# A change to a kernel

A Trainium2 kernel in raw Bass. Each change is traced through the code before it is run; then its result is given, and at the end why.

## The inputs

From the reference program:

~~~python
D_MODEL = 1024
BATCH = 1
SEQ = 256
DEPTH = 2
CTX_LEN = 256
GRID_W = 64
F_GROUPS = 4
F_GROUP_DIM = D_MODEL // 16
F_WIDTH = F_GROUPS * F_GROUP_DIM
G_HEADS = 4
G_HEAD_DIM = D_MODEL // 16
G_WIDTH = G_HEADS * G_HEAD_DIM
CHUNK = 128
A_HEADS = 8
A_NOPE = D_MODEL // 16
A_ROPE = D_MODEL // 32
A_V = D_MODEL // 16
A_QK = A_NOPE + A_ROPE
A_WIDTH = A_HEADS * A_V
Q_LORA = D_MODEL // 4
KV_LORA = D_MODEL // 8
MIX_WIDTH = F_WIDTH + G_WIDTH + A_WIDTH
IN_WIDTH = 2 * F_WIDTH + 3 * G_WIDTH + Q_LORA + KV_LORA + A_ROPE + A_WIDTH
ROPE_BASE = 10000.0
EPS = 1e-6
Q_BLOCK = 128
DEPTH_2 = 1
HEAD_DIM = 64
N_HEADS = 8
DILATED_GROUPS = ((128, 1), (512, 4), (2048, 16))
N_GROUPS = len(DILATED_GROUPS)
ATTN_WIDTH = N_HEADS * HEAD_DIM
CONV_CHANNELS = 512
CONV_WIDTH = 31
D_FF = -(-8 * D_MODEL // (3 * 256)) * 256
ROPE_THETA = 10000.0
BLOCK = 128
LN_EPS = 1e-5
QKV_COLS = N_GROUPS * 3 * ATTN_WIDTH
IN_COLS = QKV_COLS + 2 * CONV_CHANNELS + 2 * D_MODEL
def setup_inputs(seed=0):
    out = dict(first_inputs(seed))
    for name, value in second_inputs(seed + 1).items():
        if name != "x":
            out[name + "_2"] = value
    return out
def setup_inputs(seed=0):
    import zlib
    import numpy as np
    out = dict(_drawn_inputs(seed))
    spreads = {}
    factors = {'ctx': 5.461,
     'b_mod': 5.493,
     'norm_g': 7.166,
     'g_ln_g': 8.0,
     'g_bs': 8.0,
     'q_a_g': 8.0,
     'w_uq': 2.822,
     'kv_a_g': 8.0,
     'q_norm_g': 8.0,
     'k_norm_g': 8.0,
     'conv_b_2': 200.0,
     'conv_ln_g_2': 130.523,
     'conv_ln_b_2': 200.0,
     'ln1_b_2': 2.76,
     'ln2_b_2': 2.884,
     'conv_w_2': 4.691,
     'w_conv_out_2': 3.876}
    for name, (base, spread) in spreads.items():
        noise = np.random.default_rng([zlib.crc32(name.encode()), seed]).standard_normal(out[name].shape)
        drawn = base * np.exp(spread * noise) if base else spread * noise
        out[name] = __import__('jax').numpy.asarray(drawn.astype(out[name].dtype))
    for name, factor in factors.items():
        out[name] = (out[name] * factor).astype(out[name].dtype)
    return out
~~~

## The kernel

This version passes the check below. Parts that the changes do not touch are left out, as marked.

~~~python
import math
from contextlib import ExitStack
import numpy as np
import concourse.bass as bass
from concourse import mybir
F32 = mybir.dt.float32
F32R = mybir.dt.float32r
I32 = mybir.dt.int32
ALU = mybir.AluOpType
ACT = mybir.ActivationFunctionType
AX = mybir.AxisListType
P = 128
D = 1024
T = 256
TT = 512
KD = D // P
# ... lines 17 to 19 left out
LN_EPS = 1e-5
ALPHA = 2.0 ** 0.25
# ... lines 22 to 58 left out
class Sig:
    def __init__(self, sem, step=1):
        self.sem, self.step, self.n, self.at, self.counting = sem, step, 0, {}, True
    def up(self, key=None):
        self.n += self.step
        if key is not None and self.counting:
            self.at[key] = self.n
        return self.sem, self.step
# ... lines 67 to 69 left out
    def now(self):
        return self.sem, self.n
    def __getitem__(self, key):
        return self.sem, (self.at.get(key, 0) if self.counting else self.at[key])
class Eng:
    def __init__(self, e):
        self.e, self.seen = e, {}
    def wait_ge(self, *points):
        top = {}
        for p in points:
            if p is not None:
                top[p[0].name] = max(top.get(p[0].name, p), p, key=lambda x: x[1])
        for name, (sem, v) in top.items():
            if v > self.seen.get(name, 0):
                self.seen[name] = v
                self.e.wait_ge(sem, v)
class Psum:
    def __init__(self, ps):
        self.ps, self.bank, self.freed = ps, {}, {}
# ... lines 89 to 91 left out
    def take(self, key, n=1, hold=False, at=None):
        free = [i for i in (range(9 - n) if at is None else (at,)) if not any(j in self.held for j in range(i, i + n))]
        if not free:
            raise RuntimeError("no PSUM bank is free")
        i = min(free, key=lambda i: (max(self.age[i:i + n]), i))
        self.clock += 1
        self.bank[key] = i
        out = []
        for j in range(i, i + n):
            if self.holder[j] is not None:
                out += self.freed.get(self.holder[j], [])
            self.holder[j], self.age[j] = key, self.clock
            if hold:
                self.held.add(j)
        return out
    def drop(self, key, n=1):
# ... lines 108 to 111 left out
    def give(self, key, *points):
        self.freed[key] = points
    def ap(self, key, n=512, at=0, parts=slice(0, P)):
        b = self.bank.get(key, 0)
        return self.ps[parts, b * 512 + at:b * 512 + at + n]
class Weights:
    def __init__(self, K):
        self.K, self.plan, self.splits, self.rank, self.of, self.given, self.given_raw = K, [], [], [], {}, {}, {}
# ... lines 120 to 122 left out
    def take(self, key, desc, n, split):
        c = self.pos
        self.pos += 1
        if c == len(self.plan):
            self.plan.append((desc, n, split))
            self.rank.append(len(self.splits))
            self.of[key] = c
            if split:
                self.splits.append(c)
        return c
# ... lines 133 to 135 left out
    def hi(self, c):
        s = self.rank[c] % NHL
        return self.K.whi[:, s * CH:s * CH + self.plan[c][1]]
    def lo(self, c):
# ... lines 140 to 152 left out
def geometry(K):
    G = []
    for l in range(2):
# ... lines 156 to 178 left out
        g.V = area(4 * 512).rearrange("p (t n) -> p t n", t=4)
# ... lines 180 to 182 left out
        g.K = area(8 * TT).rearrange("p (h n) -> p h n", h=8)
# ... lines 184 to 195 left out
        G.append(g)
# ... lines 197 to 205 left out
    g.rot = g.P2
# ... lines 207 to 212 left out
    G.append(g)
    return G
XC = slice(256, 512)
# ... lines 216 to 228 left out
    for nm, m, a, b in places:
# ... lines 230 to 232 left out
BESIDE = (halves(*(("agate", m, 2 * m, 2 * m + 1) for m in range(4)), ("ggate", 0, 9, 11), ("gu", 0, 13, 15), ("ggate", 1, 17, 19), ("gu", 1, 21, 23), ("gws", 0, 25, 25)),
          halves(*(("agate", m, 2 * m, 2 * m + 1) for m in range(4)), ("gu", 1, 9, 11), ("gws", 0, 12, 12)))
def fills(i):
    return FILL[i:i + 1] if i < 16 else FILL[16 + (0, 2, 3, 5)[i - 16]:16 + (2, 3, 5, 6)[i - 16]]
def taps_of(n, m):
# ... lines 238 to 244 stand in the diff
        if not split:
            pe.wait_ge(W.landed(c))
            return c, W.raw(c), None
        pe.wait_ge(LO[W.rank[c]])
        return c, W.hi(c), W.lo(c)
    def lin(key, wname, l, cols, kk, xh, xl, N, xw, at=None):
        free = ps.take(key, at=at)
        c, wh, wl = weights(key, (wname, l, tuple(kk), cols), len(kk) * P)
        o = ps.ap(key, N)
        pe.wait_ge(*free)
        for j, k in enumerate(kk):
# ... lines 256 to 263 left out
        W.given[c] = M.now()
    def lin_first(key, wname, l, cols, n, xh, xl, N, xw):
        free = ps.take(key, hold=True)
        c, wh, wl = weights(key, (wname, l, tuple(range(KD)), cols), KD * P)
        o = ps.ap(key, N)
        pe.wait_ge(*free)
# ... lines 270 to 276 left out
    def lin_rest(begun, xh, xl, N, xw):
        key, c, wh, wl, n = begun
# ... lines 279 to 286 left out
        W.given[c] = M.now()
        ps.drop(key)
    def lin_wide(key, wname, cols, xw):
        free = ps.take(key)
        c, wh, wl = weights(key, (wname, 0, tuple(range(KD)), cols), KD * P)
        pe.wait_ge(*free)
# ... lines 293 to 298 left out
        W.given[c] = M.now()
    def lin_many(specs, xw):
        got = []
        for key, wname, l, cols, xh, xl, N in specs:
            free = ps.take(key)
            got.append((weights(key, (wname, l, tuple(range(KD)), cols), KD * P), free))
        for k in range(KD):
            b = slice(k * P, (k + 1) * P)
            pe.wait_ge(xw(k))
            for (key, wname, l, cols, xh, xl, N), ((c, wh, wl), free) in zip(specs, got):
                o = ps.ap(key, N)
                pe.wait_ge(*free)
# ... lines 311 to 317 left out
    def lin_tm(key, wname, l, cols, n, xh, xl, tiles, per, xw, side=None, mid=None):
        free = []
        for t in tiles:
            free += ps.take((*key, t))
        for g in range(0, KD, per):
            kk = range(g, min(g + per, KD))
            c, wh, wl = weights((*key, "w", g // per), (wname, l, tuple(kk), cols), len(kk) * n)
            pe.wait_ge(*free)
# ... lines 326 to 344 left out
    def mod_g(l, n, g):
        key = ("mod", l, n)
        if g == 0:
            pe.wait_ge(*ps.take(key, hold=True))
# ... lines 349 to 368 left out
    def mod_t(l, n):
        key = ("modT", l, n)
        pe.wait_ge(A["row", l, n], *ps.take(key))
# ... lines 372 to 374 left out
    def token_sums(key, nt):
        pe.wait_ge(V[(*key, "acc")], *ps.take((*key, "s")))
# ... lines 377 to 379 left out
    def spread(key, n):
        pe.wait_ge(V[(*key, "dg")], *ps.take((*key, "b"), hold=True))
        e.matmul(ps.ap((*key, "b"), n), C("ones"), K.rs[:, 0:n], start=True, stop=True, skip_group_check=True).then_inc(*M.up((*key, "b")))
    def keep(n):
        pe.wait_ge(V["zero"], *ps.take("keep"))
# ... lines 385 to 400 left out
    def first(i, a):
        nm, m = FIRST[i]
        key = (0, nm, m)
        free = ps.take(key, hold=True) if a == 0 else ()
# ... lines 405 to 407 left out
        pe.wait_ge(*free)
# ... lines 409 to 415 left out
        W.given[c] = M.now()
# ... lines 417 to 429 left out
    def layer(l):
# ... lines 431 to 435 left out
        def spec(nm, m, full=False):
            return (l, nm, m), "w_in", l, (OFF[nm] + P * m, P), XH if full else xh, XL if full else xl, TT if full else N
        def inp(nm, m, full=False):
# ... lines 439 to 500 left out
        def spatial():
            c, ws, _ = weights((l, "gws"), ("g_ws", l, (0, 1, 2, 3), (0, 128)), 512, split=False)
            pe.wait_ge(V[l, "gvn"])
            for m in range(2):
                pe.wait_ge(*ps.take((l, "sp", m)))
# ... lines 506 to 512 left out
        def fourier():
            c, wf, _ = weights((l, "fmix"), ("w_fmix", l, (0, 1), (0, 256)), 512, split=False)
            pe.wait_ge(K.c1["cst"])
            for i, nm in enumerate(("c64", "s64")):
                pe.wait_ge(*ps.take((l, "w12", i)))
# ... lines 518 to 524 left out
            for t in tiles:
                pe.wait_ge(*ps.take((l, "vf", t)))
# ... lines 527 to 533 left out
            for m in range(2):
                pe.wait_ge(*ps.take((l, "dft", m)))
# ... lines 536 to 569 left out
        def scores(i):
# ... lines 571 to 573 left out
            pe.wait_ge(*K.heads_done(l, "q", t // 2, t % 2), *K.heads_done(l, "k", 0), *(K.heads_done(l, "k", 1) if t >= 2 else []), *ps.take(key))
            e.matmul(ps.ap(key, n), g.Q[0:96, t % 2, h, :], g.K[0:96, h, 0:n], start=True, stop=True, skip_group_check=True).then_inc(*M.up(key))
        def turned(i):
            nk = 2 if items[i][0] < 2 else 4
            key = (l, "pT", i)
            pe.wait_ge(V[l, "p", i], *ps.take(key))
# ... lines 580 to 583 left out
        def values(i):
# ... lines 585 to 587 left out
            if h == 0:
                pe.wait_ge(*ps.take(key, hold=True))
# ... lines 590 to 635 left out
        if l == 0:
# ... lines 637 to 639 left out
            pe.wait_ge(V["h", 1, "acc"], *ps.take(key))
            for j in range(4):
                e.matmul(ps.ap(key, 1, j), K.acc[:, j * P:(j + 1) * P], C("ones", 0, 1), start=j == 0, stop=False, skip_group_check=True).then_inc(*M.up("acc1"))
            pe.wait_ge(A["xsq", 1, KD - 1])
            for j in range(4):
                i = e.matmul(ps.ap(key, 1, j), K.sq[:, 512 + j * P:512 + (j + 1) * P], C("ones", 0, 1), start=False, stop=j == 3, skip_group_check=True)
# ... lines 646 to 654 left out
    g = K.G[2]
# ... lines 656 to 658 left out
    for m in range(4):
        lin(("cb", m), "w_in_2", 0, (4608 + 512 + P * m, P), range(KD), x2h, x2l, 256, xt)
        lin(("ca", m), "w_in_2", 0, (4608 + P * m, P), range(KD), x2h, x2l, 256, xt)
    late = []
    def heads2():
# ... lines 664 to 670 stand in the diff
    for gi in range(3):
        for w in range(3):
            lin_tm(("qkv", gi, w), "w_in_2", 0, (gi * 1536 + w * 512, 512), 512, x2h, x2l, [0, 1], 2, xt)
            if late:
                heads2()
            if w < 2:
                late.append((gi, w))
# ... lines 678 to 681 left out
    def scores2(i):
        qb, h = ITEMS2[i]
        w = (qb + 1) * P
        pe.wait_ge(A["heads2"], *(x for y in range(2) for x in ps.take(("s2", i + y), 1 + qb, at=2 * y if qb else None)))
        for gi in range(3):
            for y in range(2):
                r = slice(64 * y, 64 * y + 64)
                n = e.matmul(ps.ap(("s2", i + y), w, gi * w), g.Q2[r, gi, h // 2, qb * P:(qb + 1) * P], g.K2[r, gi, h // 2, 0:w], start=True, stop=True, skip_group_check=True)
        n.then_inc(*M.up(("s2", i)))
    def turned2(i):
        qb = ITEMS2[i][0]
        n = 3 * (qb + 1)
        key = ("p2T", i)
        pe.wait_ge(V["p2", i], *ps.take(key, 1 + qb, at=4 if qb else None))
# ... lines 696 to 699 left out
    def values2(i):
        qb, h = ITEMS2[i]
        nb = qb + 1
        key = ("o2", qb)
        if h == 0:
            pe.wait_ge(*ps.take(key, hold=True, at=7 - qb))
# ... lines 706 to 715 left out
    def conv_sums():
        pe.wait_ge(V["cn", "acc"], *ps.take(("cn", "m")))
        e.matmul(ps.ap(("cn", "m"), 256), C("ones"), K.acc[:, 0:256], start=True, stop=True, skip_group_check=True).then_inc(*M.up(("cn", "m")))
    for i in range(20):
# ... lines 720 to 727 left out
        if i == 8:
            token_sums(("cn2",), 2)
        if i == 9:
            spread(("cn2",), 256)
            ps.drop(("cn2", "b"))
        for what, m in fills(i):
            (gate if what == "gate" else conv_out)(m, None if i < 8 or i > 15 else 6 if i < 13 else 7)
    M.mark("attn2")
    for what, m in FILL[22:]:
        conv_out(m)
    for m in range(0, KD, 2):
        c, wh, wl = weights(("ao", m), ("w_attn_out_2", 0, (0, 1, 2, 3), (P * m, 2 * P)), 1024)
        for y in range(2):
            pe.wait_ge(V["o2"], *ps.take(("ao", m + y)))
            o = ps.ap(("ao", m + y), 256)
            for k in range(4):
                b = slice(256 * k + P * y, 256 * k + P * y + P)
                e.matmul(o, wh[:, b], K.oh[:, k, :], start=k == 0, stop=False, skip_group_check=True)
                e.matmul(o, wh[:, b], K.ol[:, k, :], start=False, stop=False, skip_group_check=True)
# ... lines 747 to 763 stand in the diff
        if 0 in ts:
            down_w[f] = weights(("fd", f), ("w_ffn_down_2", 0, (f,), (0, D)), D)
        c, wh, wl = down_w[f]
        pe.wait_ge(V["f", f])
        for t in ts:
            if f == 0:
                pe.wait_ge(*ps.take(("fd", t), 2, hold=True))
# ... lines 771 to 775 left out
        if 1 in ts:
            W.given[c] = M.now()
    down_w = {}
    for f in range(KF):
# ... lines 780 to 785 left out
        if f < 4:
            t, q = f // 2, f % 2
            pe.wait_ge(A["x3", 4 * q + 3], *ps.take(("x3t", f)))
            for j in range(4):
                i = e.transpose(ps.ap(("x3t", f), P, j * P), K.XT[:, 4 * q + j, 256 + t * P:384 + t * P], C("ident"))
            i.then_inc(*M.up(("x3t", f)))
        if 3 <= f < LAST + 3:
            down(f - 3, (0, 1))
    for t in range(2):
# ... lines 795 to 801 stand in the diff
        for j, i in W.ahead(key, n):
            if j < done[0]:
                continue
            done[0] = j + 1
            ac.wait_ge(W.landed(i), W.given.get(W.splits[j - NHL]) if j >= NHL else None)
            e.activation(W.hi(i), W.raw(i), ACT.Copy).then_inc(*HI.up(j))
    def row(l, n, prev):
        ac.wait_ge(M["mod", l, n], M[("modT", *prev)] if prev else None)
        e.activation(K.modrow[0:96, :], ps.ap(("mod", l, n), 512, parts=slice(0, 96)), ACT.Copy).then_inc(*A.up(("row", l, n)))
        ps.give(("mod", l, n), A.now())
    def square(key, src, z, n, *after):
        ac.wait_ge(*after)
        e.activation(K.sq[:, z * 512:z * 512 + n], src, ACT.Square).then_inc(*A.up(key))
    def make_h(l, k):
        for s in range(2):
# ... lines 817 to 819 left out
            e.activation(hh[:, k, c], K.sq[:, z * 256:(z + 1) * 256], ACT.Identity, bias=K.modcol(l, 0, k, s)).then_inc(*A.up(("hh", l, k, s)))
    ac.wait_ge(K.c0["cst"], V["c32z"])
    e.activation(K.c32.rearrange("p (k n) -> p k n", n=32)[:, :, 0:2], C("cvec").rearrange("p (k n) -> p k n", n=2), ACT.Silu).then_inc(*A.up("c32"))
    for k in range(KD):
        ac.wait_ge(K.x_in[k // 2]["x"])
        square(("xsq", 0, k), XT[:, k, :], k % 2, TT, V["xadd", 0, k - 2] if k >= 2 else None)
    row(0, 2, None)
    ac.wait_ge(M["h", 0, "b"])
    e.activation(K.rb[:, :], ps.ap(("h", 0, "b")), ACT.Copy).then_inc(*A.up("rb"))
# ... lines 829 to 850 left out
    def layer(l):
        g = K.G[l]
# ... lines 853 to 855 left out
        def ckv_take():
            key = (l, "ckv", 0)
            ac.wait_ge(M[key], K.c1["cst"], *bar)
            e.activation(g.ckv, ps.ap(key), ACT.Copy, scale=C("kvag", l, 1)).then_inc(*A.up((l, "ckv")))
            ac.wait_ge(M["h", l, "s"])
            e.activation(K.acc[:, :], ps.ap(key), ACT.Square).then_inc(*A.up((l, "ckvsq")))
# ... lines 862 to 868 left out
        def gate(nm, m, dst):
# ... lines 870 to 872 left out
            e.activation(dst, ps.ap(key, N), ACT.Tanh, scale=0.5).then_inc(*A.up(key))
        def fin(m):
# ... lines 875 to 877 left out
            e.activation(g.fi[:, m, cs], ps.ap(key, N), ACT.Copy).then_inc(*A.up(key))
# ... lines 879 to 882 left out
        for m in range(2):
            key = (l, "cq", m)
            ac.wait_ge(M[key], K.c1["cst"], *bar)
            e.activation(g.cq[:, m, :], ps.ap(key, N), ACT.Copy, scale=C("qag", 2 * l + m, 1)).then_inc(*A.up(key))
            e.activation(K.sq[:, m * 512:m * 512 + N], ps.ap(key, N), ACT.Square).then_inc(*A.up((l, "cqsq", m)))
# ... lines 888 to 901 left out
        if l == 1:
            e.activation(K.rs[0:32, 0:256], ps.ap((l, "kf"), 256, parts=slice(0, 32)), ACT.Copy).then_inc(*A.up((l, "kf")))
            ps.give((l, "kf"), A.now())
        for t in tiles:
            key = (l, "gvkr", t)
            e.activation(g.kr[:, t * 32:(t + 1) * 32], ps.ap(key, 32, 256), ACT.Copy).then_inc(*A.up())
            e.activation(g.gv[:, t * 256:(t + 1) * 256], ps.ap(key, 256), ACT.Copy).then_inc(*A.up((l, "gv", t)))
            ps.give(key, A.now())
        if l == 1:
            ac.wait_ge(M[l, "kfT"])
            e.activation(g.kr[:, 0:64], ps.ap((l, "kfT"), 64), ACT.Copy).then_inc(*A.up((l, "krT")))
            ps.give((l, "kfT"), A.now())
        def kn_take(p, x, *free):
            for y in range(2):
                t = 2 * p + y
                Xy = g.X[x][:, y * 768:(y + 1) * 768].rearrange("p (h d) -> p h d", h=8)
                ac.wait_ge(M[l, "kn", t], V[l, "stat"], *free)
                e.activation(Xy[:, :, 0:64], ps.ap((l, "kn", t)).rearrange("p (h d) -> p h d", h=8), ACT.Copy, scale=g.stat[:, 4 + t:5 + t]).then_inc(*A.up((l, "kn", t)))
                ps.give((l, "kn", t), A.now())
        def q_take(p, x, *free):
            for y in range(2):
                t = 2 * p + y
                ac.wait_ge(M[l, "q", t], V[l, "stat"], *free)
                e.activation(g.X[x][:, y * 768:(y + 1) * 768], ps.ap((l, "q", t), 768), ACT.Copy, scale=g.stat[:, t:t + 1]).then_inc(*A.up((l, "q", t)))
                ps.give((l, "q", t), A.now())
        def squares(nm, p, x, z, *after):
            ac.wait_ge(A.now(), *after)
            e.activation(g.scr[z], g.X[x], ACT.Square).then_inc(*A.up((l, "hsq", nm, p)))
        def heads_T(nm, p, x, y, *after):
# ... lines 931 to 933 left out
            e.activation(dst, ps.ap(key, 512, parts=slice(0, 96)).rearrange("p (h n) -> p h n", h=4), ACT.Copy, scale=C("g" + nm, l, 1, 96)).then_inc(*A.up(key))
            ps.give(key, A.now())
        def w12():
            highs((l, "fmix"))
            for i in range(2):
                key = (l, "w12", i)
                ac.wait_ge(M[key])
                e.activation(g.W12[:, i, :, :], ps.ap(key).rearrange("p (k n) -> p k n", k=2), ACT.Copy).then_inc(*A.up(key))
                ps.give(key, A.now())
        def gv_squares():
            ac.wait_ge(V[l, "gvc"])
            e.activation(g.gsq[:, 0:256 * len(tiles)], g.gv[:, tiles[0] * 256:1024], ACT.Square).then_inc(*A.up((l, "gvsq")))
# ... lines 946 to 988 left out
        def mix_highs(m):
            ac.wait_ge(M["hread", l], V[l, "dftg", m], V[l, "spg", m])
            e.activation(hh[:, m, cs], g.fg[:, m, :], ACT.Copy).then_inc(*A.up((l, "mixh", m)))
            e.activation(hh[:, 2 + m, cs], g.ug[:, m, :], ACT.Copy, scale=0.5).then_inc(*A.up((l, "mixh", 2 + m)))
# ... lines 993 to 1000 left out
        def pt(i):
# ... lines 1002 to 1004 left out
            e.activation(g.PT[:, y * 512:y * 512 + nk * P], ps.ap((l, "pT", i), nk * P), ACT.Copy).then_inc(*A.up((l, "pt", i)))
            ps.give((l, "pT", i), A.now())
        def out(t):
            ac.wait_ge(V[l, "og", t], M["hread", l])
            e.activation(hh[:, 4:8, t * P:(t + 1) * P], g.ag[:, :, t * P - x0:(t + 1) * P - x0], ACT.Copy, scale=0.5).then_inc(*A.up((l, "oh", t)))
# ... lines 1010 to 1041 left out
        for m in range(KD):
# ... lines 1043 to 1046 left out
            else:
                ac.wait_ge(M["hread", l])
                e.activation(hh[:, m, 0:256], XT[:, m, 256:512], ACT.Copy).then_inc(*A.up(("x2h", m)))
# ... lines 1050 to 1060 left out
    for m in range(4):
        highs(("cb", m))
        ac.wait_ge(M["cb", m])
        e.activation(g.Gt[:, m, :], ps.ap(("cb", m), 256), ACT.Tanh, scale=0.5).then_inc(*A.up(("cb", m)))
# ... lines 1065 to 1067 left out
    def heads2():
        gi, w = late.pop(0)
        for t in range(2):
            key = ("tT", gi, w, t)
            ac.wait_ge(M[key])
            e.activation((g.Q2, g.K2)[w][:, gi, :, t * P:(t + 1) * P], ps.ap(key).rearrange("p (j n) -> p j n", j=4), ACT.Copy).then_inc(*A.up(("heads2")))
            ps.give(key, A.now())
    for gi in range(3):
        for w in range(3):
# ... lines 1077 to 1082 left out
            else:
                for t in range(2):
                    ac.wait_ge(M["qkv", gi, w])
                    e.activation(g.V2[:, t, gi, :], ps.ap(("qkv", gi, w, t)), ACT.Copy).then_inc(*A.up("v2"))
                    ps.give(("qkv", gi, w, t), A.now())
    def gate(m):
        highs(("gate", m))
        ac.wait_ge(M["gate", m], V["cu", 3])
        e.activation(g.Gt[:, m, :], ps.ap(("gate", m), 256), ACT.Tanh, scale=0.5).then_inc(*A.up(("gate", m)))
        ps.give(("gate", m), A.now())
    def exps2(i):
# ... lines 1094 to 1097 left out
        e.activation(pb, pb, ACT.Exp, bias=g.st2[:, z:z + 1], scale=0.125, accum_out=g.st2[:, 4 + z:5 + z]).then_inc(*A.up(("exp2", i)))
    def pt2(i):
# ... lines 1100 to 1102 left out
        e.activation(g.P2T[:, y * 768:y * 768 + n], ps.ap(("p2T", i), n), ACT.Copy).then_inc(*A.up(("p2t", i)))
        ps.give(("p2T", i), A.now())
    def out2(qb):
        ac.wait_ge(M["o2", qb])
        e.activation(K.oh[:, :, qb * P:(qb + 1) * P], ps.ap(("o2", qb)).rearrange("p (k n) -> p k n", k=4), ACT.Copy).then_inc(*A.up(("o2", qb)))
    def conv_mean():
        ac.wait_ge(M["cn", "m"])
        e.activation(K.mean[:, :], ps.ap(("cn", "m"), 256), ACT.Copy, scale=1.0 / 512).then_inc(*A.up(("cn", "m")))
        ps.give(("cn", "m"), A.now())
    def conv_spread():
        ac.wait_ge(M["cn2", "b"], V["cnc", 3])
        e.activation(K.mean[:, :], ps.ap(("cn2", "b"), 256), ACT.Copy).then_inc(*A.up(("cn2", "b")))
        ps.give(("cn2", "b"), A.now())
    def conv_tanh(m):
        ac.wait_ge(V["cv", m])
        e.activation(g.U[:, m, 0:256], g.CV[:, m, :], ACT.Tanh, scale=0.5).then_inc(*A.up(("cth", m)))
    def conv_high(m):
        ac.wait_ge(V["cs", m])
        e.activation(K.ch[:, m, :], g.CV[:, m, :], ACT.Copy, scale=0.5).then_inc(*A.up(("ch", m)))
    for i in range(20):
# ... lines 1123 to 1128 left out
        if i == 6:
            for k in range(4):
                ac.wait_ge(V["cnc", k])
                e.activation(K.sq[:, k * 256:k * 256 + 256], g.CV[:, k, :], ACT.Square).then_inc(*A.up(("cnsq", k)))
# ... lines 1133 to 1141 left out
        for what, m in fills(i):
            highs((what, m))
            if what == "gate":
                gate(m)
    out2(1)
    for what, m in FILL[22:]:
        highs((what, m))
    for m in range(KD):
        if m % 2 == 0:
# ... lines 1151 to 1168 stand in the diff
    highs(("fg", 0))
    for k in range(KD):
        z = k % 4 * 256
        ac.wait_ge(V["x3t", k])
        e.activation(hh[:, k, 0:256], K.sq[:, z:z + 256], ACT.Identity, bias=C("l1b", k, 1)).then_inc(*A.up(("x3h", k)))
        if k:
            x3(k - 1)
    x3(KD - 1)
    for m in range(KF):
# ... lines 1178 to 1184 left out
        else:
            e.activation(side[:, 0:256], ps.ap(("fg", m), 256, 256), ACT.Copy).then_inc(*A.up(("fgs", m)))
# ... lines 1187 to 1189 left out
        if m:
            ac.wait_ge(M["up", m])
            e.activation(side[:, 256:512], ps.ap(("up", m), 256, 256), ACT.Copy).then_inc(*A.up(("ups", m)))
        ac.wait_ge(V["fu", m], M["fd", m - 8, 1] if m >= 8 else None)
        e.activation(K.fh[:, m % 8, :], K.AF[:, 512 + z:768 + z], ACT.Copy).then_inc(*A.up(("f", m)))
        if m < 4:
            t, q = m // 2, m % 2
            ac.wait_ge(M["x3t", m])
            e.activation(g.x3t[:, t, 512 * q:512 * q + 512], ps.ap(("x3t", m)), ACT.Copy, scale=ALPHA).then_inc(*A.up(("x3t", m)))
            ps.give(("x3t", m), A.now())
        if 3 <= m < LAST + 3:
            highs(("fd", m - 3))
    highs(("fd", LAST))
    for t in range(2):
# ... lines 1204 to 1210 stand in the diff
        for j, i in W.ahead(key, n):
            if j < done[0]:
                continue
            done[0] = j + 1
            dv.wait_ge(HI[j])
            e.tensor_tensor(W.lo(i), W.raw(i), W.hi(i), ALU.subtract).then_inc(*LO.up(j))
            W.given_raw[i] = LO.now()
    def rsqrt(v, u, w):
        dv.wait_ge(V.now())
        e.tensor_scalar(u.bitcast(I32), v.bitcast(I32), -0.5, 1595932665.0, ALU.mult, ALU.add).then_inc(*V.up())
        for i, (a, c) in enumerate(RSQRT):
            dv.wait_ge(V.now())
            e.tensor_tensor(w, u, u, ALU.mult).then_inc(*V.up())
            dv.wait_ge(V.now())
            e.scalar_tensor_tensor(out=w, in0=w, scalar=a, in1=v, op0=ALU.mult, op1=ALU.mult).then_inc(*V.up())
            dv.wait_ge(V.now())
            e.scalar_tensor_tensor(out=v if i == len(RSQRT) - 1 else u, in0=w, scalar=c, in1=u, op0=ALU.add, op1=ALU.mult).then_inc(*V.up())
    def add_up(src, first, key, *after):
        n = src.free_size()
        a = K.acc[:, 0:n]
        dv.wait_ge(V.now(), *after)
        if first:
            e.tensor_copy(a, src).then_inc(*V.up(key))
        else:
            e.tensor_tensor(a, a, src, ALU.add).then_inc(*V.up(key))
    def bias(l, n):
        key = ("modT", l, n)
# ... lines 1238 to 1246 left out
    def rstd(key, nt, nfeat, eps):
# ... lines 1248 to 1251 left out
        rsqrt(v, u, w)
        dv.wait_ge(V.now())
        e.tensor_tensor(K.rs[:, 0:nt * P].rearrange("p (t n) -> p t n", n=P), C("ident").unsqueeze(1).broadcast_to([P, nt, P]), v.unsqueeze(2).broadcast_to([P, nt, P]),
                        ALU.mult).then_inc(*V.up((*key, "dg")))
    def h_tmp(l, k):
        for s in range(2):
            c = slice(256 * s, 256 * s + 256)
            z = (2 * k + s) % 4
            dv.wait_ge(M["h", l, "b"], V["mod", l, 2 + k // 4], V["mod", l, k // 4], V["h", l, k - 2] if k >= 2 else V["h", l, "acc"])
            e.scalar_tensor_tensor(out=K.sq[:, z * 256:(z + 1) * 256], in0=XT[:, k, c], scalar=K.modcol(l, 1, k, s), in1=ps.ap(("h", l, "b"))[:, c],
# ... lines 1262 to 1264 left out
    def h_low(l, k):
        for s in range(2):
# ... lines 1267 to 1269 left out
            e.scalar_tensor_tensor(out=hl[:, k, c], in0=K.sq[:, z * 256:(z + 1) * 256], scalar=K.modcol(l, 0, k, s), in1=hh[:, k, c], op0=ALU.add, op1=ALU.subtract).then_inc(*V.up(("h", l, k)))
# ... lines 1271 to 1283 left out
    def first_tmp(k):
        for s in range(2):
            c = slice(256 * s, 256 * s + 256)
            dv.wait_ge(A["rb"], V["mod", 0, 2 + k // 4])
            e.scalar_tensor_tensor(out=K.htmp[:, k, c], in0=XT[:, k, c], scalar=K.modcol(0, 1, k, s), in1=K.rb[:, c], op0=ALU.mult, op1=ALU.mult).then_inc(*V.up(("tmp", 0, k, s)))
    def first_low(k):
        for s in range(2):
            c = slice(256 * s, 256 * s + 256)
            dv.wait_ge(A["hh", 0, k, s])
            e.scalar_tensor_tensor(out=hl[:, k, c], in0=K.htmp[:, k, c], scalar=K.modcol(0, 0, k, s), in1=hh[:, k, c], op0=ALU.add, op1=ALU.subtract).then_inc(*V.up(("h", 0, k)))
# ... lines 1294 to 1310 left out
    def layer(l):
# ... lines 1312 to 1317 left out
        for nm, m in FIRST if l == 0 else FIRST[:5]:
# ... lines 1319 to 1323 left out
        for i, nm in enumerate(("gqr", "gkr")):
# ... lines 1325 to 1353 left out
        e.tensor_scalar(mu, mu, -1.0 / 64, None, ALU.mult, ALU.bypass).then_inc(*V.up())
# ... lines 1355 to 1587 left out
        for m in range(KD):
            key = (l, "wout", m)
            lows(key, 4 if l == 0 and m == KD - 1 else 3)
            for s in range(2):
# ... lines 1592 to 1595 left out
                e.scalar_tensor_tensor(out=XT[:, m, c], in0=ps.ap(key)[:, 256 * s - x0:256 * s - x0 + 256], scalar=K.modcol(l, 2, m, s), in1=XT[:, m, c], op0=ALU.mult, op1=ALU.add).then_inc(*V.up((l, "res", m)))
# ... lines 1597 to 1600 left out
            if l == 1:
                dv.wait_ge(A["x2h", m], M["hread", l])
                e.tensor_tensor(hl[:, m, 0:256], XT[:, m, 256:512], hh[:, m, 0:256], ALU.subtract).then_inc(*V.up(("x2", m)))
# ... lines 1604 to 1615 left out
    e.tensor_scalar(C("convw"), C("convw"), 0.5, None, ALU.mult, ALU.bypass).then_inc(*V.up())
# ... lines 1617 to 1634 left out
    def turn(gi, w, t):
        key = ("qkv", gi, w, t)
# ... lines 1637 to 1641 left out
        dv.wait_ge(M["qkv", gi, w], V.now(), M[("tT", gi, w - 1, t) if w else ("tT", gi - 1, 1, t)] if w or gi else None)
        e.tensor_tensor(r1.rearrange("p (h n) -> p h n", n=32), x.rearrange("p (h n) -> p h n", n=32), C("cos2", 32 * t, 32).unsqueeze(1).broadcast_to([P, 16, 32]), ALU.mult).then_inc(*V.up())
        e.tensor_tensor(q4[:, :, 0, :], p4[:, :, 1, :], C("nsin2", 32 * t, 32).unsqueeze(1).broadcast_to([P, 8, 32]), ALU.mult).then_inc(*V.up())
        e.tensor_tensor(q4[:, :, 1, :], p4[:, :, 0, :], C("sin2", 32 * t, 32).unsqueeze(1).broadcast_to([P, 8, 32]), ALU.mult).then_inc(*V.up(("parts", gi, w, t)))
        ps.give(key, V.now())
    for gi in range(3):
# ... lines 1648 to 1654 left out
    def maxes2(i):
# ... lines 1656 to 1666 left out
        e.tensor_scalar(mx, mx, -0.125, None, ALU.mult, ALU.bypass).then_inc(*V.up(("max2", i)))
    def norm2(i):
# ... lines 1669 to 1674 left out
        e.tensor_scalar(pb, pb, sm, None, ALU.mult, ALU.bypass).then_inc(*V.up(("p2", i)))
    def out2(qb):
        dv.wait_ge(A["o2", qb])
        c = slice(qb * P, (qb + 1) * P)
        e.tensor_tensor(K.ol[:, :, c], ps.ap(("o2", qb)).rearrange("p (k n) -> p k n", k=4), K.oh[:, :, c], ALU.subtract).then_inc(*V.up("o2"))
# ... lines 1680 to 1685 left out
    def conv_centre():
        dv.wait_ge(A["cn", "m"])
        for k in range(4):
            e.tensor_tensor(g.CV[:, k, :], g.CV[:, k, :], K.mean[:, :], ALU.subtract).then_inc(*V.up(("cnc", k)))
    def conv_squares():
        for k in range(4):
            add_up(K.sq[:, k * 256:k * 256 + 256], k == 0, ("cn2", "acc"), A["cnsq", k], M["cn", "m"])
    def conv_scale(m):
        dv.wait_ge(A["cn2", "b"], V.now())
        e.scalar_tensor_tensor(out=g.CV[:, m, :], in0=g.CV[:, m, :], scalar=C("cg", m, 1), in1=K.mean[:, :], op0=ALU.mult, op1=ALU.mult).then_inc(*V.up())
        dv.wait_ge(V.now())
        e.tensor_scalar(g.CV[:, m, :], g.CV[:, m, :], C("cb", m, 1), None, ALU.add, ALU.bypass).then_inc(*V.up(("cv", m)))
# ... lines 1698 to 1700 left out
    def conv_low(m):
        dv.wait_ge(A["ch", m], V["cs", m])
        e.scalar_tensor_tensor(out=K.cl[:, m, :], in0=g.CV[:, m, :], scalar=0.5, in1=K.ch[:, m, :], op0=ALU.mult, op1=ALU.subtract).then_inc(*V.up(("ch", m)))
    for i in range(20):
# ... lines 1705 to 1710 left out
        if i == 2:
            assert not taps
            for k in range(4):
                add_up(g.CV[:, k, :], k == 0, ("cn", "acc"), M["h", 1, "s"])
# ... lines 1715 to 1718 left out
        if i == 8:
            rstd(("cn2",), 2, 512, LN_EPS)
# ... lines 1721 to 1729 left out
        for what, m in fills(i):
            if what == "cout":
                conv_out(m)
            else:
                lows((what, m))
    out2(1)
    for what, m in FILL[22:]:
        conv_out(m)
    def merge_low(m):
        dv.wait_ge(A["mg", m])
        e.scalar_tensor_tensor(out=hl[:, m, 0:256], in0=g.Gt[:, m, :], scalar=0.5, in1=hh[:, m, 0:256], op0=ALU.mult, op1=ALU.subtract).then_inc(*V.up(("mg", m)))
    for m in range(KD):
        if m % 2 == 0:
            lows(("ao", m))
        dv.wait_ge(M["ao", m], A["gate", m], M["attn2"])
        e.scalar_tensor_tensor(out=g.Gt[:, m, :], in0=g.Gt[:, m, :], scalar=1.0, in1=ps.ap(("ao", m), 256), op0=ALU.add, op1=ALU.mult).then_inc(*V.up())
        ps.give(("ao", m), V.now())
        dv.wait_ge(V.now())
        e.tensor_tensor(g.Gt[:, m, :], g.Gt[:, m, :], g.Gt[:, 8 + m, :], ALU.add).then_inc(*V.up(("mgs", m)))
# ... lines 1749 to 1771 stand in the diff
        e.scalar_tensor_tensor(out=hl[:, k, 0:256], in0=K.sq[:, z:z + 256], scalar=C("l1b", k, 1), in1=hh[:, k, 0:256], op0=ALU.add, op1=ALU.subtract).then_inc(*V.up(("x3", k)))
# ... lines 1773 to 1779 stand in the diff
    x3_low(KD - 1)
    for m in range(KF):
        z = m % 2 * 256
        lows(("fg", m))
        lows(("up", m))
# ... lines 1785 to 1788 left out
            e.tensor_tensor(h, K.AF[:, z:z + 256], ps.ap(("up", m), 256), ALU.mult).then_inc(*V.up(("fu", m)))
# ... lines 1790 to 1795 left out
            e.tensor_tensor(side[:, 256:512], side[:, 256:512], ps.ap(("up", m), 256), ALU.add).then_inc(*V.up(("upa", m)))
# ... lines 1797 to 1800 left out
        e.tensor_tensor(K.fl[:, m % 8, :], h, K.fh[:, m % 8, :], ALU.subtract).then_inc(*V.up(("f", m)))
# ... lines 1802 to 1804 left out
    for t in range(2):
        nm, v, u, w = (K.nrm[:, 6 * t + i:6 * t + i + 1] for i in (0, 1, 2, 3))
        x, y = g.x3t[:, t, :], g.yt[:, t, :]
        dv.wait_ge(M["fd", KF - 1, t], A["x3t", 2 * t + 1])
        e.tensor_tensor_reduce(x, ps.ap(("fd", t), D), x, 1.0, 0.0, ALU.add, ALU.add, nm).then_inc(*V.up())
        dv.wait_ge(V.now())
        e.tensor_scalar(nm, nm, -1.0 / D, None, ALU.mult, ALU.bypass).then_inc(*V.up(("lnm", t)))
        dv.wait_ge(V.now(), K.l2_in["rows"])
        e.scalar_tensor_tensor(out=y, in0=x, scalar=nm, in1=g.l2g, op0=ALU.add, op1=ALU.mult).then_inc(*V.up())
        dv.wait_ge(A["lnv", t])
        e.tensor_scalar(v, v, 1.0 / D, LN_EPS, ALU.mult, ALU.add).then_inc(*V.up())
        rsqrt(v, u, w)
        dv.wait_ge(V.now())
        for q in range(2):
# ... lines 1819 to 1831 stand in the diff
    for i in range(4):
        e.dma_start(K.XT[:, 2 * i:2 * i + 2, :], K.xin[:, 2 * i * TT:(2 * i + 2) * TT].rearrange("p (k n) -> p k n", k=2)).then_inc(*K.x_in[i].up("x"))
    def piece(i):
        for j in range(4 * i, 4 * i + 4):
            e.dma_start(K.early(j), K.wmod[j]).then_inc(*K.m_in[j].up("in"))
    at = 0
    def chunks(a, b):
        nonlocal at
        for c in range(a, b):
            _, n, split = W.plan[c]
            if c >= NRAW:
                sp.wait_ge((W.given_raw if W.plan[c - NRAW][2] else W.given).get(c - NRAW))
            e.dma_start(W.raw(c), K.wpack[at:at + P * n].rearrange("(p n) -> p n", n=n)).then_inc(*K.s_raw[c % NRAW].up())
            at += P * n
    def mods(q):
        for g in range(4):
            sp.wait_ge(K.mm[("mod", *MODS[q - 1])] if 0 < q < 6 else K.mm["mod", 0, 1] if q == 0 else K.mm[0, "pv", 30])
# ... lines 1849 to 1866 left out
    at_out = W.of[0, "wout", 7] + 1
# ... lines 1868 to 1870 left out
    chunks(at_out, len(W.plan))
    for t in range(2):
        for q in range(2):
            sp.wait_ge(K.dve["y", t, q])
            e.dma_start(K.out[t * P:(t + 1) * P, 512 * q:512 * q + 512], K.G[2].yt[:, t, 512 * q:512 * q + 512]).then_inc(*K.s_out.up("out"))
    sp.wait_ge(K.s_out["out"])
def build(nc, cpack, xin, wpack, wmod, wuq, wukv, l2rows, out):
    with ExitStack() as ctx:
        K = State()
# ... lines 1880 to 1883 left out
        K.cpack, K.xin, K.wpack, K.wmod, K.wuq, K.wukv, K.l2rows, K.out = cpack, xin, wpack, wmod, wuq, wukv, l2rows, out
        K.NAF = 22408
        K.cst = sb("cst", [P, C_SB])
        K.XT = sb("XT", [P, KD, TT])
        K.hx = sb("hx", [P, 2, KD, TT], F32R)
        K.hh, K.hl = K.hx[:, 0, :, :], K.hx[:, 1, :, :]
        K.raw = sb("raw", [P, NRAW * CH])
        K.whi = sb("whi", [P, NHL * CH], F32R)
        K.wlo = sb("wlo", [P, NHL * CH], F32R)
        K.AF = sb("AF", [P, K.NAF])
        K.wk = sb("wk", [P, 1536])
# ... lines 1895 to 1900 stand in the diff
        K.uq = sb("uq", [P, 1536])
        K.c32 = sb("c32", [P, 256])
        K.rtab = sb("rtab", [P, 256])
        K.zero = sb("zero", [P, 256])[:, :]
        pst = ctx.enter_context(nc.psum_tensor("ps", [P, 8 * 512], F32))
        K.htmp = K.AF[:, 16384:20480].rearrange("p (k n) -> p k n", k=KD)
        K.rb = K.AF[:, 20480:20992]
        K.fh, K.fl = K.hh[:, :, 256:512], K.hl[:, :, 256:512]
        K.ch, K.cl = K.hh[:, 0:4, 256:512], K.hl[:, 0:4, 256:512]
        K.oh, K.ol = K.hh[:, 4:8, 256:512], K.hl[:, 4:8, 256:512]
        def const(name, a=0, n=None, parts=P):
# ... lines 1912 to 1914 left out
            return K.cst[0:parts, off + a:off + a + (m - a if n is None else n)]
        def modcol(l, what, k, s):
            c = l * 48 + 8 * (what * 2 + k // 4) + 2 * (k % 4) + s
# ... lines 1918 to 1920 left out
        def mslot(q, g):
            G = K.G[0]
            if q >= 6:
                return G.late[:, 4096 * (q - 6) + 1024 * g:4096 * (q - 6) + 1024 * g + 1024].rearrange("p (k n) -> p k n", k=2)
            return (G.ag[:, 0:2, :], G.ag[:, 2:4, :], G.ug, G.Pb.rearrange("p (a n) -> p a n", a=4)[:, 0:4:3, :])[g]
        def heads_done(l, nm, p, *ys):
            return [x for y in (ys or (0, 1)) for x in (K.dve[l, nm + "T", p, y, 0], K.act[l, nm + "T", p, y, 4])]
        K.C, K.modcol, K.heads_done, K.early, K.mslot = const, modcol, heads_done, early, mslot
        K.mm, K.act, K.dve, K.pool, K.hi, K.lo = sig("mm_done"), sig("act_done"), sig("dve_done"), sig("pool_done"), sig("w_high"), sig("w_low")
        K.s_raw = [sig(f"raw_in{i}", 16) for i in range(NRAW)]
        K.x_in = [sig(f"x_in{i}", 16) for i in range(4)]
        K.m_in = [sig(f"mod_in{i}", 16) for i in range(16)]
        K.mw_in = [sig(f"modw_in{i}", 16) for i in range(8)]
        K.c0, K.c1, K.c2, K.uq_in, K.ukv_in, K.l2_in, K.s_out = (sig(n, 16) for n in ("c0_in", "c1_in", "c2_in", "uq_in", "ukv_in", "l2_in", "out_done"))
        sigs = [K.mm, K.act, K.dve, K.pool, K.hi, K.lo, *K.s_raw, *K.x_in, *K.m_in, *K.mw_in, K.c0, K.c1, K.c2, K.uq_in, K.ukv_in, K.l2_in, K.s_out]
        K.ps, K.W = Psum(pst), Weights(K)
        K.G = geometry(K)
        for program in (tensor_program, sync_program, scalar_program, vector_program, gpsimd_program):
            program(K, Dry())
        plan = K.W.plan
# ... lines 1941 to 1944 left out
        K.W.begin()
# ... lines 1946 to 1971 left out
    for nm, m in (("c64", np.cos(b)), ("s64", np.sin(b))):
# ... lines 1973 to 1982 left out
    ar, ac = (row[:, None] * inv[None]).astype(f32), (col[:, None] * inv[None]).astype(f32)
# ... lines 1984 to 2008 left out
    I = {k: np.asarray(v) for k, v in inputs.items()}
# ... lines 2010 to 2030 left out
    for nm, src in (("gq", "q_norm_g"), ("gk", "k_norm_g")):
# ... lines 2032 to 2042 left out
    for nm, (off, n) in C_AT.items():
# ... lines 2044 to 2071 left out
~~~

## The check

Each version is built for the chip and then run in the instruction-level simulator with its race detector on. The run must end, and the outputs must be finite and agree with the reference within bounds. A version can fail by a data race, a semaphore race, a deadlock, NaN or inf, wrong values, a read of memory that it has not written, or a refusal by the build. The simulator fills memory that was never written with NaN and refuses most reads of bytes that still belong to an earlier tile.

## Change 1, to the kernel above

~~~diff
--- before.py
+++ after.py
@@ -238,7 +238,7 @@
     return [(j, m) for j in range(n)]
 TAPS = [(j, 0) for j in range(8)] + [t for i in range(31) for t in (((i + 8, 0),) if i < 23 else ()) + ((i, 1),)] + [(j, m) for j in range(31) for m in (2, 3)]
 def tensor_program(K, e):
-    pe, M, A, V, LO, W, ps, C = Eng(e), K.mm, K.act, K.dve, K.lo, K.W, K.ps, K.C
+    pe, M, A, V, G, LO, W, ps, C = Eng(e), K.mm, K.act, K.dve, K.pool, K.lo, K.W, K.ps, K.C
     hh, hl = K.hh, K.hl
     def weights(key, desc, n, split=True):
         c = W.take(key, desc, n, split)
@@ -664,7 +664,7 @@
         gi, w = late.pop(0)
         for t in range(2):
             key = ("tT", gi, w, t)
-            pe.wait_ge(K.pool["turn", gi, w, t], *ps.take(key))
+            pe.wait_ge(G["turn", gi, w, t], *ps.take(key))
             for j in range(4):
                 i = e.transpose(ps.ap(key, P, j * P), g.rot[:, t * 1024 + j * P:t * 1024 + (j + 1) * P], C("ident"))
             i.then_inc(*M.up(key))
@@ -747,17 +747,19 @@
                 i = e.matmul(o, wl[:, b], K.oh[:, k, :], start=False, stop=k == 3, skip_group_check=True)
             i.then_inc(*M.up(("ao", m + y)))
         W.given[c] = M.now()
+    def ln1_sum(what, *parts):
+        key = ("ln1", what)
+        free = ps.take(key)
+        for j, (x, there) in enumerate(parts):
+            pe.wait_ge(there, *free)
+            i = e.matmul(ps.ap(key, 256), C("ones"), x, start=j == 0, stop=j == len(parts) - 1, skip_group_check=True)
+        i.then_inc(*M.up(key))
     for m in range(KD):
         lin(("wo", m), "w_o_2", 0, (P * m, P), range(KD), x2h, x2l, 256, lambda k: V["mg", k])
-    def ln_sums(nm):
-        pe.wait_ge(V[nm, "acc"], *ps.take((nm, "m")))
-        e.matmul(ps.ap((nm, "m"), 256), C("ones"), K.acc[:, 0:256], start=True, stop=True, skip_group_check=True).then_inc(*M.up((nm, "m")))
-        pe.wait_ge(*ps.take((nm, "v")))
-        for k in range(KD):
-            pe.wait_ge(A[nm, "sq", k])
-            z = k % 4 * 256
-            e.matmul(ps.ap((nm, "v"), 256), C("ones"), K.sq[:, z:z + 256], start=k == 0, stop=k == KD - 1, skip_group_check=True).then_inc(*M.up((nm, "v", k)))
-    ln_sums("ln1")
+        if m == 4:
+            ln1_sum("c", (K.acc[:, 0:256], G["x1sum", 3]))
+    ln1_sum("m", (K.acc[:, 0:256], G["x1sum", 6]), (K.XT[:, 7, XC], V["x1", 7]))
+    ln1_sum("v", (K.x1[0], G["sqsum", 6]), (K.sq[:, 768:1024], A["x1sq", 7]))
     keep(11)
     xt3 = lambda k: V["x3", k]
     def down(f, ts):
@@ -795,7 +797,7 @@
         for f in range(LAST, KF):
             down(f, (t,))
 def scalar_program(K, e):
-    ac, M, A, V, HI, W, ps, C = Eng(e), K.mm, K.act, K.dve, K.hi, K.W, K.ps, K.C
+    ac, M, A, V, G, HI, W, ps, C = Eng(e), K.mm, K.act, K.dve, K.pool, K.hi, K.W, K.ps, K.C
     hh, hl, XT = K.hh, K.hl, K.XT
     done = [0]
     def highs(key, n=NHL - 1):
@@ -1151,18 +1153,23 @@
             highs(("ao", m))
         ac.wait_ge(V["mgs", m], M["attn2"])
         e.activation(hh[:, m, 0:256], g.Gt[:, m, :], ACT.Copy, scale=0.5).then_inc(*A.up(("mg", m)))
+    def x1_square(m):
+        z = m % 4 * 256
+        ac.wait_ge(V["x1c", m], G["sqsum", m - 4] if m >= 5 else G["sqsum", 1] if m == 4 else None)
+        e.activation(K.sq[:, z:z + 256], K.x1[3] if m == 7 else XT[:, m, XC], ACT.Square).then_inc(*A.up(("x1sq", m)))
     for m in range(KD):
         highs(("wo", m))
+        if m == 5:
+            ac.wait_ge(M["ln1", "c"])
+            e.activation(K.mean[:, :], ps.ap(("ln1", "c"), 256), ACT.Copy, scale=1.0 / 512).then_inc(*A.up(("ln1", "c")))
+            ps.give(("ln1", "c"), A.now())
+            for k in range(3):
+                x1_square(k)
+        if m == 6:
+            for k in range(3, 7):
+                x1_square(k)
     e.dma_start(K.AF[:, 3072:5120], K.l2rows).then_inc(*K.l2_in.up("rows"))
-    def ln_sums(nm):
-        ac.wait_ge(M[nm, "m"])
-        e.activation(K.mean[:, :], ps.ap((nm, "m"), 256), ACT.Copy, scale=1.0 / D).then_inc(*A.up((nm, "m")))
-        ps.give((nm, "m"), A.now())
-        for k in range(KD):
-            z = k % 4 * 256
-            ac.wait_ge(V[nm, "c", k], M[nm, "v", k - 4] if k >= 4 else None)
-            e.activation(K.sq[:, z:z + 256], XT[:, k, XC], ACT.Square).then_inc(*A.up((nm, "sq", k)))
-    ln_sums("ln1")
+    x1_square(7)
     def x3(k):
         z = k % 4 * 256
         e.activation(XT[:, k, XC], K.sq[:, z:z + 256], ACT.Identity, bias=C("l1b", k, 1)).then_inc(*A.up(("x3", k)))
@@ -1204,7 +1211,7 @@
         ac.wait_ge(V["lnm", t])
         e.activation(K.AF[:, 9216:10240], g.x3t[:, t, :], ACT.Square, bias=K.nrm[:, 6 * t:6 * t + 1], accum_out=K.nrm[:, 6 * t + 1:6 * t + 2]).then_inc(*A.up(("lnv", t)))
 def vector_program(K, e):
-    dv, M, A, V, HI, LO, W, ps, C = Eng(e), K.mm, K.act, K.dve, K.hi, K.lo, K.W, K.ps, K.C
+    dv, M, A, V, G, HI, LO, W, ps, C = Eng(e), K.mm, K.act, K.dve, K.pool, K.hi, K.lo, K.W, K.ps, K.C
     hh, hl, XT = K.hh, K.hl, K.XT
     done = [0]
     def lows(key, n=NHL - 2):
@@ -1749,23 +1756,29 @@
         if m:
             merge_low(m - 1)
     merge_low(KD - 1)
+    def x1_centre(m):
+        dv.wait_ge(A["ln1", "c"], V["x1", m], G["x1sum", max(m, 1)] if m < 7 else None)
+        e.tensor_tensor(K.x1[3] if m == 7 else XT[:, m, XC], XT[:, m, XC], K.mean[:, :], ALU.subtract).then_inc(*V.up(("x1c", m)))
     for m in range(KD):
         lows(("wo", m))
         dv.wait_ge(M["wo", m])
-        e.scalar_tensor_tensor(out=XT[:, m, XC], in0=XT[:, m, XC], scalar=ALPHA, in1=ps.ap(("wo", m), 256), op0=ALU.mult, op1=ALU.add).then_inc(*V.up())
+        e.scalar_tensor_tensor(out=XT[:, m, XC], in0=XT[:, m, XC], scalar=ALPHA, in1=ps.ap(("wo", m), 256), op0=ALU.mult, op1=ALU.add).then_inc(*V.up(("x1", m)))
         ps.give(("wo", m), V.now())
-        add_up(XT[:, m, XC], m == 0, ("ln1", "acc"), M["cn2", "s"])
-    def ln_wide(nm):
-        dv.wait_ge(A[nm, "m"])
-        for k in range(KD):
-            e.tensor_tensor(XT[:, k, XC], XT[:, k, XC], K.mean[:, :], ALU.subtract).then_inc(*V.up((nm, "c", k)))
-        v, y, w = K.rs[:, 0:256], K.rs[:, 256:512], K.acc[:, 0:256]
-        dv.wait_ge(M[nm, "v", KD - 1])
-        e.tensor_scalar(v, ps.ap((nm, "v"), 256), 1.0 / D, LN_EPS, ALU.mult, ALU.add).then_inc(*V.up())
-        ps.give((nm, "v"), V.now())
-        rsqrt(v, y, w)
-        return v
-    r = ln_wide("ln1")
+        for k in {5: (0, 1, 2), 6: (3, 4, 5, 6), 7: (7,)}.get(m, ()):
+            x1_centre(k)
+    r, y, w = K.rs[:, 0:256], K.rs[:, 256:512], K.acc[:, 0:256]
+    d, d2 = K.x1[1], K.x1[2]
+    dv.wait_ge(M["ln1", "m"])
+    e.scalar_tensor_tensor(out=d, in0=ps.ap(("ln1", "m"), 256), scalar=1.0 / D, in1=K.mean[:, :], op0=ALU.mult, op1=ALU.subtract).then_inc(*V.up("x1d"))
+    ps.give(("ln1", "m"), V.now())
+    dv.wait_ge(V.now())
+    e.tensor_tensor(d2, d, d, ALU.mult).then_inc(*V.up())
+    dv.wait_ge(V.now())
+    e.tensor_scalar(d2, d2, LN_EPS, None, ALU.subtract, ALU.bypass).then_inc(*V.up())
+    dv.wait_ge(M["ln1", "v"], V.now())
+    e.scalar_tensor_tensor(out=r, in0=ps.ap(("ln1", "v"), 256), scalar=1.0 / D, in1=d2, op0=ALU.mult, op1=ALU.subtract).then_inc(*V.up())
+    ps.give(("ln1", "v"), V.now())
+    rsqrt(r, y, w)
     def x3_low(k):
         z = k % 4 * 256
         dv.wait_ge(A["x3h", k])
@@ -1773,7 +1786,7 @@
     dv.wait_ge(V.now())
     for k in range(KD):
         z = k % 4 * 256
-        dv.wait_ge(A["x3", k - 4] if k >= 4 else None, V.now())
+        dv.wait_ge(A["x3", k - 4] if k >= 4 else None, V.now(), G["x1m", k])
         e.scalar_tensor_tensor(out=K.sq[:, z:z + 256], in0=XT[:, k, XC], scalar=C("l1g", k, 1), in1=r, op0=ALU.mult, op1=ALU.mult).then_inc(*V.up(("x3t", k)))
         if k:
             x3_low(k - 1)
@@ -1819,13 +1832,31 @@
             c = slice(512 * q, 512 * q + 512)
             e.scalar_tensor_tensor(out=y[:, c], in0=y[:, c], scalar=v, in1=g.l2b[:, c], op0=ALU.mult, op1=ALU.add).then_inc(*V.up(("y", t, q)))
 def gpsimd_program(K, e):
-    gp, V, rot = Eng(e), K.dve, K.G[2].rot
+    gp, A, V, G, rot = Eng(e), K.act, K.dve, K.pool, K.G[2].rot
     for gi in range(3):
         for w in range(2):
             for t in range(2):
                 a, b = rot[:, t * 1024:t * 1024 + 512], rot[:, t * 1024 + 512:t * 1024 + 1024]
                 gp.wait_ge(V["parts", gi, w, t])
-                e.tensor_tensor(a, a, b, ALU.add).then_inc(*K.pool.up(("turn", gi, w, t)))
+                e.tensor_tensor(a, a, b, ALU.add).then_inc(*G.up(("turn", gi, w, t)))
+    x, acc = (lambda m: K.XT[:, m, XC]), K.acc[:, 0:256]
+    def x1_sum(m):
+        gp.wait_ge(V["x1", m], G.now())
+        e.tensor_tensor(acc, x(0) if m == 1 else acc, x(m), ALU.add).then_inc(*G.up(("x1sum", m)))
+    def sq_sum(m):
+        z = m % 4 * 256
+        gp.wait_ge(A["x1sq", m], G.now())
+        e.tensor_tensor(K.x1[0], K.sq[:, 0:256] if m == 1 else K.x1[0], K.sq[:, z:z + 256], ALU.add).then_inc(*G.up(("sqsum", m)))
+    for m in range(1, 6):
+        x1_sum(m)
+    for m in range(1, 3):
+        sq_sum(m)
+    x1_sum(6)
+    for m in range(3, 7):
+        sq_sum(m)
+    gp.wait_ge(V["x1d"])
+    for k in range(KD):
+        e.tensor_tensor(x(k), x(k) if k < 7 else K.x1[3], K.x1[1], ALU.subtract).then_inc(*G.up(("x1m", k)))
 def sync_program(K, e):
     sp, W = Eng(e), K.W
     e.dma_start(K.cst[:, 0:C_EARLY], K.cpack[:, 0:C_EARLY]).then_inc(*K.c0.up("cst"))
@@ -1895,6 +1926,7 @@
         K.sq, K.rs = K.wk[:, 0:1024], K.wk[:, 1024:1536]
         K.acc = sb("acc", [P, 512])
         K.mean = K.acc[:, 256:512]
+        K.x1 = [K.AF[:, 9216 + 256 * i:9472 + 256 * i] for i in range(4)]
         K.mod = sb("mod", [P, 96])
         K.modrow = sb("modrow", [P, 512])
         K.nrm = sb("nrm", [P, 12])
~~~

### Trace

1. Hunks in order.
- Tensor program gains `G = K.pool`; `heads2` only changes how it names that signal.
- `ln_sums` goes. `ln1_sum` comes, giving three PSUM groups: ("ln1","c") issued after `lin(("wo", 4))`, then "m" and "v". They read `K.acc[:, 0:256]`, XT[7], `K.x1[0]` and `K.sq[:, 768:1024]`.
- Scalar: `x1_square` writes the K.sq slots; the evacuation of "c" into K.mean moves to m == 5.
- Vector: the key ("x1", m) is added, `x1_centre` is added, `add_up` is removed, and new arithmetic gives r, d and d2.
- The x3t loop adds a wait on G["x1m", k].
- GpSimd: x1_sum(1..6) in K.acc, sq_sum(1..6) in K.x1[0], and eight subtractions.
- Build: K.x1 is four 256-column views of AF at 9216 to 10240.

2. Removed waits. `add_up` waited on `M["cn2", "s"]` before the first write of acc. Now the first write is GpSimd's x1_sum(1), behind `V["x1", 1]`, which is behind `M["wo", 1]`. The matmul of cn2 "s" precedes wo 1 on TensorE, and the Trainium skill (TensorE page) states that matmuls complete in program order. The old reader of acc is therefore covered. Between its own steps GpSimd waits `G.now()`, so acc is updated in a real chain.

3. The accumulation of acc by trips. m=1: wait V x1,1; acc = x0 + x1. m=2: acc += x2. m=3: acc += x3, signal x1sum 3. m=4: `gp.wait_ge(V["x1", m], G.now())`, then `tensor_tensor(acc, ..., x(4))` in place. m=6 is the last, and x7 is added on TensorE as a second part. Totals are right: "c" covers 4 × 128 = 512 features, matching `scale=1.0 / 512`.

4. Does anything keep x1_sum(4) from writing acc while the "c" matmul reads it? The reader is `e.matmul(ps.ap(key, 256), C("ones"), x, ...)` with x = `K.acc[:, 0:256]`, behind only `G["x1sum", 3]` and the PSUM frees. Its place on TensorE is after `lin(("wo", m), ...)` with m = 4. Let the last matmul of wo 4 bring mm_done to n; "c" brings it to n+1.
- Vector at m = 4: `dv.wait_ge(M["wo", m])` needs n, then signals V x1,4.
- GpSimd x1_sum(4) needs V x1,4 and its own x1sum 3, and writes acc.
Neither asks for n+1.

5. Could the wait be met through another chain? At m = 4 Vector also runs `lows(("wo", 4))`, which waits HI[j]. Scalar's HI[j] waits `W.given.get(W.splits[j - NHL])`. With lookahead of NHL-2, the slot asked for was given by a chunk before wo 4, so at most an earlier M value. Scalar waits `M["ln1", "c"]` only in its m == 5 trip after `highs(("wo", 5))`, and Vector meets that through `A["ln1", "c"]` in x1_centre(0), after ("x1", 5). That is too late for ("x1", 4). GpSimd waits on A only in sq_sum, which comes after x1_sum(5). The lines inside `lin` that raise the signal are left out, but its key is given before `ln1_sum` is called, so its value cannot include "c". The write of acc by x1_sum(4) and the read by the "c" matmul are unordered on `K.acc[:, 0:256]`.

6. Is x1_sum(5) likewise open? It needs V x1,5, which needs M wo,5, later than "c" on TensorE with in-order completion. Only trip 4 is exposed.

7. K.sq slots. Squares 0 to 3 fill fresh slots. Square 4 writes slot 0 after sqsum 1, which read slots 0 and 1; 5 waits sqsum 1, 6 waits sqsum 2, 7 waits sqsum 3. Each is the last reader of that slot. The "v" matmul reads slot 3 after A x1sq 7, and K.x1[0] after sqsum 6. These agree.

8. Deadlock. Vector m=5 needs A ln1 c, which needs M c, which needs x1sum 3; all available. Squares 0..2 need x1c 0..2. GpSimd sq_sum(1), (2) need squares 1 and 2. Then x1_sum(6) needs V x1,6, signalled before x1_centre(3) of trip 6, which waits `G["x1sum", 3]` up to `G["x1sum", 6]`. Scalar squares 3..6 follow; square 6 needs sqsum 2, already done. No cycle.

9. Centring and statistics. x1_centre(0) writes XT[0] after x1sum 1, which read it; centre(6) after x1sum 6. For m = 7 the result goes to K.x1[3], so XT[7] stays raw for the "m" group. d = total/1024 − mean; d2 = d² − eps; r = v/1024 − d2 = variance + eps. The algebra holds. Each `scalar_tensor_tensor` has one PSUM input.

10. GpSimd's last loop writes XT[k] after V x1d, which followed M ln1 m, so the TensorE read of XT[7] is over. Squares 0 to 6 were read before sqsum 6 on the same queue: square 0 precedes square 1 on Scalar. Operands are in SBUF, which GpSimd may touch. rsqrt's scratch is acc[0:256], whose "m" reader has finished. Who else uses AF 9216 to 10240 at that time is in left-out geometry lines; nothing is concluded.

11. Weighing. The sums, slots and cycle checks close; the single fault found is step 5's. It exists on every schedule as an unordered pair, whether or not the matmul wins in time, and a race detector should report it before any output is compared. The forecast is a data race on `K.acc[:, 0:256]` between TensorE's ("ln1", "c") read and GpSimd's x1_sum(4) write.

Verdict before the run: it fails with a data race (chance of passing: 6 in 100).

### Result

The version failed with a data race.

~~~text
RaceCondition: Single-core race (core 0)
WRITE(acc) without proper synchronization with prior op READ(acc) which is PE instruction #3621, but this WRITE is only synchronized with PE instructions through #3620.
Prior Instruction I-4196 :  PE Matmult wait:S[pool_done]>=15 out=[dt.float32@ps_set:[[4096, 128], [1, 256]]] in=[dt.float32@acc_set:[[512, 128], [1, 256]], dt.float32@cst_set+86:[[2528, 128], [1, 128]]] start_tensor_calc=True stop_tensor_calc=True tile_size=(128, 128) tile_position=(0, 0)  update:S[mm_done]++1
Current Instruction I-5452 :  PL TensorTensor wait:S[pool_done]>=15 out=[dt.float32@acc_set:[[512, 128], [1, 256]]] in=[dt.float32@acc_set:[[512, 128], [1, 256]], dt.float32@XT_set+2304:[[4096, 128], [1, 256]]] op=AluOpType.add  update:S[pool_done]++1
~~~

## Why change 1 failed

Another version passed the same check. Against the failing version:

~~~diff
--- before.py
+++ after.py
@@ -1841,7 +1841,7 @@
                 e.tensor_tensor(a, a, b, ALU.add).then_inc(*G.up(("turn", gi, w, t)))
     x, acc = (lambda m: K.XT[:, m, XC]), K.acc[:, 0:256]
     def x1_sum(m):
-        gp.wait_ge(V["x1", m], G.now())
+        gp.wait_ge(V["x1", m], G.now(), K.mm["ln1", "c"] if m == 4 else None)
         e.tensor_tensor(acc, x(0) if m == 1 else acc, x(m), ALU.add).then_inc(*G.up(("x1sum", m)))
     def sq_sum(m):
         z = m % 4 * 256
~~~

`ln1_sum("c", (K.acc[:, 0:256], G["x1sum", 3]))` reads the first four tiles' running sum while GpSimd goes on adding into the same columns. The twelve "turn" adds make pool_done 12, so x1sum 3 is 15, the value both instructions in the message wait for. x1_sum(4) waits `V["x1", m], G.now()`. V x1,4 follows `M["wo", 4]`, which is PE #3620; the "c" matmul is #3621. Nothing makes x1_sum(4) wait for #3621, so its in-place write of acc is unordered with that read.

In the kernel before the change, Vector made the whole sum (one copy, then seven adds) before the one matmul on `V[nm, "acc"]`, and `K.acc[:, 0:256]` was next written as rsqrt scratch only after `M[nm, "v", KD - 1]`, later on TensorE.

The repair adds `K.mm["ln1", "c"] if m == 4 else None`, which waits for the reader's own completion. That is a cure, and later sums follow through `G.now()`.

The deciding rule is that engines are ordered only by semaphores; the Trainium skill's architecture page says so and calls unsynchronised access to the same memory a real hazard. On a chip pool_done 15 can release both at once, so "c" may include part of tile 4 (not run).

The trace in hindsight. The forecast was right, with the right cause. Step 4 decided it: the reader raises mm_done to n+1, while the writer's chain needs only n. That matches #3621 against "through #3620". Step 5 looked for another chain and found none; it leans partly on unprinted lookahead lines, and the message agrees with it. Recounting x1sum 3 gives 12 + 3 = 15, as printed. The passing version keeps every other line of the change, so the simulator accepts the slot reuse of step 7, the wait cycle of step 8, the algebra of step 9 and the AF columns step 10 left open. Its pass also shows that the new wait makes no deadlock.

To carry over. When a running sum moves to another engine and a partial value is read midway, check that the next in-place add waits for that reader's own completion, not only for the producer of its new operand.
